# A change to a kernel

A Trainium2 kernel in raw Bass. Each change is traced through the code before it is run; then its result is given, and at the end why.

## The inputs

From the reference program:

~~~python
D_MODEL = 1024
BATCH = 1
SEQ = 512
DEPTH = 2
N_GROUPS = 4
GROUP = D_MODEL // N_GROUPS
CHUNK = 64
HGRN_HEADS = 4
GLA_HEADS = 4
GLA_KEY = GROUP // (2 * GLA_HEADS)
GLA_GATE_RANK = 16
GLA_GATE_NORM = 16.0
RWKV_HEADS = 4
RWKV_HEAD = GROUP // RWKV_HEADS
RWKV_DECAY_RANK = 64
RWKV_A_RANK = 64
RWKV_V_RANK = 32
RWKV_GATE_RANK = 160
RWKV_LNX_EPS = 64e-5
RET_HEADS = 4
RET_KEY = GROUP // RET_HEADS
ROPE_BASE = 10000.0
HGRN_COLS = (GROUP, GROUP, GROUP, GROUP)
GLA_COLS = (GLA_HEADS * GLA_KEY, GLA_HEADS * GLA_KEY, GROUP, GLA_GATE_RANK, GROUP)
RWKV_COLS = (GROUP, GROUP, GROUP, RWKV_DECAY_RANK, RWKV_A_RANK, RWKV_GATE_RANK)
RET_COLS = (GROUP, GROUP, GROUP, GROUP)
MIXER_COLS = (sum(HGRN_COLS), sum(GLA_COLS), sum(RWKV_COLS), sum(RET_COLS))
IN_COLS = sum(MIXER_COLS)
FFN_DENSE = 2816
N_EXPERTS = 8
TOP_K = 2
FFN_EXPERT = 1408
N_DENSE = (DEPTH + 1) // 2
N_MOE = DEPTH // 2
DN_ALPHA = (2.0 * DEPTH) ** 0.25
DN_BETA = (8.0 * DEPTH) ** -0.25
DEPTH_2 = 1
def setup_inputs(seed=0):
    out = dict(first_inputs(seed))
    for name, value in second_inputs(seed + 1).items():
        if name != "x":
            out[name + "_2"] = value
    return out
def setup_inputs(seed=0):
    import zlib
    import numpy as np
    out = dict(_drawn_inputs(seed))
    spreads = {}
    factors = {'hgrn_lb_logits': 2.89,
     'hgrn_norm_g': 21.505,
     'gla_gate_b': 3.937,
     'gla_norm_g': 18.705,
     'rwkv_w2': 3.565,
     'rwkv_a0': 3.14,
     'rwkv_k_k': 8.0,
     'rwkv_k_a': 5.276,
     'rwkv_r_k': 4.347,
     'rwkv_lnx_g': 28.781,
     'rwkv_lnx_b': 8.0,
     'rwkv_v0': 61.192,
     'conv_b_2': 2.984,
     'b_rg_2': 40.306,
     'b_ig_2': 22.272,
     'sinks_2': 4.179,
     'ffn2_post_g_2': 3.734,
     'rwkv_v1': 8.0,
     'rwkv_v2': 8.0}
    for name, (base, spread) in spreads.items():
        noise = np.random.default_rng([zlib.crc32(name.encode()), seed]).standard_normal(out[name].shape)
        drawn = base * np.exp(spread * noise) if base else spread * noise
        out[name] = jnp.asarray(drawn.astype(out[name].dtype))
    for name, factor in factors.items():
        out[name] = (out[name] * factor).astype(out[name].dtype)
    return out
~~~

## The kernel

This version passes the check below. Parts that the changes do not touch are left out, as marked.

~~~python
import numpy as np
import concourse.bass as bass
from concourse import mybir
F32 = mybir.dt.float32
I32 = mybir.dt.int32
U32 = mybir.dt.uint32
ACT = mybir.ActivationFunctionType
ALU = mybir.AluOpType
AX = mybir.AxisListType
P = 128
SEQ = 512
D = 1024
TT = SEQ // P
DT = D // P
HALF = 512
GROUP = 256
NHEAD = 4
HD = 64
LEVELS = 7
FU = 11
FPASS = FU * P
N_EXPERTS = 8
# ... lines 23 to 63 left out
FRING = 3
XR0 = 0
# ... lines 66 to 73 left out
CAP = 160
# ... lines 75 to 90 left out
NCF = sum(n for _, n in CF.values())
# ... lines 92 to 108 left out
class Signal:
    def __init__(self, nc, name):
        self.sem, self.base, self.sent = nc.alloc_semaphore(name), 0, 0
# ... lines 112 to 121 left out
    def wait(self):
        self.eng.wait_ge(*self.count.at(self.count.sent))
# ... lines 124 to 130 left out
        self.act = Steps(k.nc.scalar, k.sig("act_steps"))
    def sig(self, name):
        return self.k.sig(f"{self.name}_{name}")
# ... lines 134 to 145 left out
class HeadNorm(Part):
    def norm(self, O, SQ, gate, out, eps, small, center=False, gain=None, add=None):
        self.O, self.SQ, self.gate, self.out, self.eps, self.gain, self.add, self.center = O, SQ, gate, out, eps, gain, add, center
        SM, N = self.k.SM, TT * NHEAD
# ... lines 150 to 189 left out
class Linear(HeadNorm):
# ... lines 191 to 194 left out
        self.W, self.N = self.T * SEQ, self.hpt * HD
        self.V, self.DEC, self.VD = V, DEC, VD
        self.KT = KT.rearrange("p (c n) -> p c n", c=TT - 1)
        self.S = k.area(G_S, 2048)
# ... lines 199 to 204 left out
        nc, PS = self.nc, self.k.PS
# ... lines 206 to 209 left out
                mm = nc.tensor.transpose(PS[:, o:o + P], self.K[:, j * SEQ + c * P:j * SEQ + (c + 1) * P], self.k.cf("ident"))
# ... lines 211 to 229 left out
    def pe_state(self, c):
        nc, PS, N = self.nc, self.k.PS, self.N
# ... lines 232 to 237 left out
    def dve_state(self, c):
        nc, s, N, z = self.nc, self.dve, self.N, self.k.bank(0, GROUP)
# ... lines 240 to 266 left out
class Decay(Linear):
    def decay(self, l, q, key, D, op, before, Q, prod):
        k = self.k
        self.l, self.q, self.K, self.D, self.op, self.before = l, q, key, D, op, before
# ... lines 271 to 280 left out
    def halves(self, x, h):
# ... lines 282 to 328 left out
    def pe_level(self, l):
        nc, PS, h = self.nc, self.k.PS, 1 << l
# ... lines 331 to 337 left out
        for c in range(TT):
            for j in range(self.T):
                o = self.at(l) + (c * NHEAD + j * self.hpt) * 64
                cols = slice(j * SEQ + c * P, j * SEQ + (c + 1) * P)
# ... lines 342 to 375 left out
        S = self.S.rearrange("p (n i) -> p n i", i=P)
# ... lines 377 to 388 left out
        nc, PS = self.nc, self.k.PS
# ... lines 390 to 401 left out
class Hgrn(Decay):
    def __init__(self, k, l, before):
# ... lines 404 to 408 left out
        D = [f] + [k.area(at[i], 512 >> i) for i in range(LEVELS - 1)] + [dec]
# ... lines 410 to 454 left out
class Gla(Decay):
    def __init__(self, k, l, before):
        super().__init__(k, "gla")
        at = [G_D + 1024 - (1024 >> i) for i in range(LEVELS + 1)]
        D = [k.area(at[i], 512 >> i) for i in range(LEVELS + 1)]
# ... lines 460 to 484 left out
        s.link(nc.scalar.activation(self.g, self.g, ACT.Exp, scale=-1.0))
# ... lines 486 to 498 left out
        nc.scalar.activation(self.all_decays, self.all_decays, ACT.Exp, scale=1.0 / 16.0).then_inc(*self.d_ready.up())
# ... lines 500 to 604 left out
    def bank(self, b, n=HALF):
        return self.k.PS[:, R_PS + b * HALF:R_PS + b * HALF + n]
# ... lines 607 to 614 left out
        if (eng is nc.scalar or eng is nc.vector) and p in (4, 5) or eng is nc.tensor and p == 6:
# ... lines 616 to 746 left out
                mm = nc.tensor.transpose(self.bank(2 + j)[:, c * P:(c + 1) * P], heads, self.k.cf("ident"))
# ... lines 748 to 783 left out
        nc.scalar.activation(self.Bt, self.c, ACT.Exp, scale=-1.0).then_inc(*self.exps.up())
# ... lines 785 to 815 left out
class Rwkv(HeadNorm):
# ... lines 817 to 826 left out
        self.X = [x[:, h % 2 * SEQ:(h % 2 + 1) * SEQ].rearrange("p (c i) -> p c i", i=P) for h, x in enumerate((self.r, self.r, self.v, self.v))]
        self.tokens = [k.area(R_TOK + 1024 * i, TT, GROUP) for i in range(4)]
        self.PT, self.Y = self.r, self.v.rearrange("p (t n) -> p t n", n=GROUP)
# ... lines 830 to 844 left out
    def bank(self, b, n=HALF):
        return self.k.PS[:, R_PS + b * HALF:R_PS + b * HALF + n]
# ... lines 847 to 893 left out
                mm = nc.tensor.transpose(self.k.PS[:, o:o + P], self.turns[i][:, j * SEQ + c * P:j * SEQ + (c + 1) * P], self.k.cf("ident"))
# ... lines 895 to 931 left out
                mm = nc.tensor.transpose(self.bank(h)[:, c * P:(c + 1) * P], self.U[:, h, c, :], self.k.cf("ident"))
# ... lines 933 to 971 left out
        nc, PS = self.nc, self.k.PS
# ... lines 973 to 979 left out
    def pe_solved_queries(self):
        nc, PS = self.nc, self.k.PS
        AT = self.tokens[0]
# ... lines 983 to 988 left out
    def act_bare_values(self):
        nc = self.nc
        nc.scalar.wait_ge(*self.pre_mm.at(1))
        nc.scalar.activation(self.Y.rearrange("p c n -> p (c n)"), self.k.PS[:, R_PS + 2 * HALF:R_PS + 4 * HALF], ACT.Copy).then_inc(*self.yp_ready.up())
    def act_solved_queries(self):
        nc = self.nc
        nc.scalar.wait_ge(*self.pre_mm.at(3))
        nc.scalar.activation(self.PT, self.k.PS[:, R_PS:R_PS + 2 * HALF], ACT.Copy).then_inc(*self.yp_ready.up())
    def pe_u0(self):
        nc, PS = self.nc, self.k.PS
# ... lines 999 to 1004 left out
    def dve_u0(self):
        nc = self.nc
        nc.vector.wait_ge(*self.pre_mm.at(2))
        nc.vector.tensor_copy(self.U0.rearrange("p c n -> p (c n)"), self.k.PS[:, R_PS + 2 * HALF:R_PS + 4 * HALF]).then_inc(*self.u0_ready.up())
    def pe_scan_sa(self, c):
        nc = self.nc
        cols = lambda j: slice(j * SEQ + c * P, j * SEQ + (c + 1) * P)
# ... lines 1012 to 1060 left out
    def act_scan_out(self, c):
        nc = self.nc
        nc.scalar.wait_ge(*self.out_mm.at(c + 1))
        nc.scalar.activation(self.O[:, c, :], self.bank(2 + c % 2, GROUP), ACT.Copy).then_inc(*self.o_ready.up())
    def pe_gate(self):
        nc, PS = self.nc, self.k.PS
# ... lines 1067 to 1073 left out
    def pool_extra(self):
        pool, N = self.nc.gpsimd, TT * NHEAD
# ... lines 1076 to 1078 left out
        pool.tensor_tensor(flat(self.extra), flat(self.tokens[3]), self.bonus.unsqueeze(2).broadcast_to([P, N, HD]), ALU.mult).then_inc(*self.extra_ready.up())
# ... lines 1080 to 1085 left out
class Kernel:
    def __init__(self, nc, ap):
        self.nc, self.ap, self.counts, self.spare, self.made = nc, ap, {}, {}, 0
        self.rotary = nc.dram_tensor("rotary", (2, P, SEQ), F32, kind="Internal").ap()
        self.tokens = nc.dram_tensor("tokens", (SEQ, D), F32, kind="Internal").ap()
# ... lines 1091 to 1097 left out
        self.H = place("h_tok", TT * D).rearrange("p (t d) -> p t d", d=D)
# ... lines 1099 to 1105 left out
        self.XR = place("x_split", 2 * DT * SEQ, XR0, F32R).rearrange("p (s k t) -> p s k t", s=2, t=SEQ)
        self.HID = place("hidden_split", 2 * FU * SEQ, HID0, F32R).rearrange("p (s f t) -> p s f t", s=2, t=SEQ)
        self.GSPL = place("gate_up_split", FRING * 4 * D, GSPL0, F32R).rearrange("p (r s u k f) -> p r s (u k f)", r=FRING, s=2, u=2, f=P)
        self.DSPL = place("down_split", FRING * 2 * HALF, DSPL0, F32R).rearrange("p (r s n) -> p r s n", r=FRING, s=2)
        self.WSPL = [place(f"w_split{r}", 2 * DT * PW, WSP0 + r * 2 * DT * PW, F32R).rearrange("p (s n) -> p s n", s=2) for r in range(PSPL)]
        self.HIDS = place("hidden_slots_split", 2 * FU * CAP, HIDS0, F32R).rearrange("p (s f t) -> p s f t", s=2, t=CAP)
        self.XE = place("x_slots_split", 2 * DT * CAP, XE0, F32R).rearrange("p (k s t) -> p k s t", s=2, t=CAP)
        self.PSEL = place("pick", TT * CAP, PSEL0, F32R).rearrange("p (t n) -> p t n", n=CAP)
        self.PT = place("scatter", 2 * SEQ, PT0, F32R).rearrange("p (j t) -> p j t", t=SEQ)
        self.YE = place("y_slots_split", 4 * D, TT * D - self.arena_at, F32R).rearrange("p (s j d) -> p s j d", s=2, j=2)
# ... lines 1116 to 1121 left out
        self.PS = nc.alloc_psum_tensor("psum", [P, 8 * HALF], F32)
# ... lines 1123 to 1127 left out
    def sig(self, name):
        if name not in self.counts:
            if name not in self.spare and (self.made < MOST_SIGNALS or name.startswith(LASTING)):
                self.spare[name], self.made = Signal(self.nc, f"{name}_{self.made}"), self.made + 1
            self.counts[name] = self.spare.pop(name if name in self.spare else next(iter(self.spare)))
        return self.counts[name]
    def close(self):
        for name, s in list(self.counts.items()):
# ... lines 1136 to 1141 stand in the diff
    def par(self, l, name, i=0):
        a = PAR[name][0] + l * NPAR + i
        return self.PAR[:, a:a + 1]
    def bank(self, b, n=HALF):
        return self.PS[:, b * HALF:b * HALF + n]
    def first_units(self, gate, up, kind="ffn", n=2):
        def ahead(sp):
            for r in range(n):
                for u, w in enumerate((gate, up)):
                    sp.dma_start(self.GRAW[:, r, u * D:(u + 1) * D].rearrange("p (k f) -> p k f", k=DT),
# ... lines 1152 to 1163 left out
    def stage_ffn(self, passes, gate_w, up_w, down_w, factor):
        nc, H, XR, HID, TMP = self.nc, self.H, self.XR, self.HID, self.TMP
        GSPL, DSPL, GRAW, DRAW = self.GSPL, self.DSPL, self.GRAW, self.DRAW
        g_loaded = [self.sig(f"ffn_gate_up_loaded{r}") for r in range(FRING)]
        d_loaded = [self.sig(f"ffn_down_loaded{r}") for r in range(FRING)]
        g_hi, g_lo, d_hi, d_lo, g_mm, d_mm, silu_done, prod_done, hid_hi, hid_lo, sum_mm, acc_done = (self.sig(n) for n in (
            "ffn_gate_up_hi_ready", "ffn_gate_up_lo_ready", "ffn_down_hi_ready", "ffn_down_lo_ready", "ffn_gate_up_products", "ffn_down_products",
            "ffn_silu_done", "ffn_hidden_product_done", "ffn_hidden_hi_ready", "ffn_hidden_lo_ready", "ffn_half_summed", "ffn_sum_done"))
        G, N = passes * FU, passes * 2 * FU
        EARLY = 1
        def g_waits(eng, g, *counts):
            if g >= FRING:
                for c in counts:
                    eng.wait_ge(*c.at(g - FRING + 1))
        def split_waits(eng, g, *counts):
# ... lines 1179 to 1181 left out
        with nc.Block() as block:
            @block.sync
            def _(sp):
# ... lines 1185 to 1190 left out
                def load_d(n):
                    i, r = divmod(n, 2 * FU)
                    half, f = divmod(r, FU)
                    g_waits(sp, n, d_hi, d_lo)
                    sp.dma_start(DRAW[:, n % FRING, :], down_w(i)[f * P:(f + 1) * P, half * HALF:(half + 1) * HALF]).then_inc(*d_loaded[n % FRING].up(16))
# ... lines 1196 to 1205 left out
            def _(pe):
                def gate_up(g):
# ... lines 1208 to 1211 left out
                    elif g >= FU:
                        pe.wait_ge(*acc_done.at((g // FU) * 2 * TT))
# ... lines 1214 to 1221 left out
                def down(n):
                    i, r = divmod(n, 2 * FU)
                    half, f = divmod(r, FU)
# ... lines 1225 to 1227 left out
                    if half == 0:
                        pe.wait_ge(*hid_lo.at(g + 1))
                        if f == 0 and i > 0:
                            pe.wait_ge(*acc_done.at(i * 2 * TT - TT))
# ... lines 1232 to 1238 left out
                    mm.then_inc(*d_mm.up())
# ... lines 1240 to 1247 left out
            def _(act):
                def split_g(g):
                    r = g % FRING
                    act.wait_ge(*g_loaded[r].at(32 * (g // FRING + (r > 1))))
                    g_waits(act, g, g_mm)
                    nc.scalar.activation(GSPL[:, r, 0, :], GRAW[:, r, :], ACT.Copy).then_inc(*g_hi.up())
                def split_d(n):
                    r = n % FRING
                    act.wait_ge(*d_loaded[r].at(16 * (n // FRING + 1)))
                    g_waits(act, n, d_mm)
                    nc.scalar.activation(DSPL[:, r, 0, :], DRAW[:, r, :], ACT.Copy).then_inc(*d_hi.up())
                split_g(1)
                for i in range(passes):
                    for f in range(FU):
# ... lines 1262 to 1270 left out
                        if i > 0:
                            act.wait_ge(*d_mm.at(i * 2 * FU))
                        nc.scalar.activation(HID[:, 0, f, :], TMP[:, f % 2, :], ACT.Copy).then_inc(*hid_hi.up())
# ... lines 1274 to 1279 left out
            def _(dve):
                def split_g(g):
                    r = g % FRING
                    split_waits(dve, g, g_hi)
                    nc.vector.tensor_tensor(GSPL[:, r, 1, :], GRAW[:, r, :], GSPL[:, r, 0, :].bitcast(F32), ALU.subtract).then_inc(*g_lo.up())
                def split_d(n):
                    r = n % FRING
                    dve.wait_ge(*d_hi.at(n + 1))
                    nc.vector.tensor_tensor(DSPL[:, r, 1, :], DRAW[:, r, :], DSPL[:, r, 0, :].bitcast(F32), ALU.subtract).then_inc(*d_lo.up())
                def add(i, half):
                    dve.wait_ge(*d_mm.at(i * 2 * FU + (half + 1) * FU))
                    for t in range(TT):
                        y = H[:, t, half * HALF:(half + 1) * HALF]
                        b = self.bank(4 - 4 * half + t)
                        if i > 0:
                            ins = nc.vector.tensor_tensor(y, y, b, ALU.add)
                        elif factor == 0.0:
                            ins = nc.vector.tensor_copy(y, b)
                        else:
                            ins = nc.vector.scalar_tensor_tensor(y, y, factor, b, ALU.mult, ALU.add)
                        ins.then_inc(*acc_done.up())
                split_g(1)
                for i in range(passes):
                    for f in range(FU):
# ... lines 1304 to 1310 left out
                        nc.vector.tensor_tensor(HID[:, 1, f, :], TMP[:, f % 2, :], HID[:, 0, f, :].bitcast(F32), ALU.subtract).then_inc(*hid_lo.up())
# ... lines 1312 to 1322 left out
    def area(self, off, *dims):
        n = int(np.prod(dims))
        a = self.A[:, off:off + n]
        if len(dims) == 2:
            a = a.rearrange("p (a b) -> p a b", b=dims[1])
        elif len(dims) == 3:
            a = a.rearrange("p (a b c) -> p a b c", b=dims[1], c=dims[2])
        return a
# ... lines 1331 to 1354 left out
    def stage_to_feature(self, src, dst, scale=None, split=None, ahead=None, early=None):
        nc, PS = self.nc, self.PS
        turned, moved, parts = self.sig("turned_to_feature"), self.sig("feature_tile_copied"), self.sig("feature_tile_split")
        ident = self.cf("ident")
# ... lines 1359 to 1401 left out
    def stage_stream(self, w, pieces, units, raw_at, copy_out, parts=1, engines=2, row=None, shift=None, beside=None, ring=PSPL, banks=8, early=0):
        nc, XR, WSPL = self.nc, self.XR, self.WSPL
        loaded = [self.sig(f"w_piece_loaded{r}") for r in range(PRAW)]
        hi, lo, used, done, row_loaded = (self.sig(n) for n in ("w_piece_hi_ready", "w_piece_lo_ready", "w_piece_used", "projection_products", "gain_rows_loaded"))
# ... lines 1406 to 1570 left out
    def stage_mixers(self, l):
        nc = self.nc
        E = Retention(self)
        H = Hgrn(self, l, E)
        L = Gla(self, l, H)
        R = Rwkv(self, l)
# ... lines 1577 to 1874 left out
    def stage_router(self, router):
        nc, SM = self.nc, self.SM
        rw = self.area(0, DT, N_EXPERTS)
        lg, pr, top, idx, idf = self.area(64, TT, 8), self.area(96, TT, 8), self.area(128, TT, 8), self.area(160, TT, 8), self.area(192, TT, 8)
# ... lines 1879 to 1962 left out
    def stage_slots(self, ahead):
# ... lines 1964 to 1970 left out
        with nc.Block() as block:
# ... lines 1972 to 1977 left out
            def _(pool):
                pool.memset(self.area(XR0 + D, D), 0.0).then_inc(*cleared.up())
# ... lines 1980 to 1984 left out
            def _(dve):
# ... lines 1986 to 1997 left out
                s.link(nc.vector.tensor_reduce(mx, self.bank(1, 8), AX.X, ALU.max))
# ... lines 1999 to 2008 left out
            def _(pe):
                for n in ("gate_up_products", "down_products", "pick_turned", "gathered", "scattered"):
# ... lines 2011 to 2017 left out
    def stage_moe(self, gate_w, up_w, down_w):
        nc, H, HID, TMP, XE, PSEL, PT, YE = self.nc, self.H, self.HIDS, self.TMP, self.XE, self.PSEL, self.PT, self.YE
        GSPL, DSPL, GRAW, DRAW, SM = self.GSPL, self.DSPL, self.GRAW, self.DRAW, self.SM
        N, E, DU = CAP, N_EXPERTS, 2 * FU
# ... lines 2022 to 2024 left out
        rows, more = self.area(XR0, D), self.area(XR0 + D, D)
        idx = self.A[:, XR0 + 2 * D:XR0 + 2 * D + 2].bitcast(U32)
        idx_mm, idx_ready, asked, rows_loaded = (self.sig(n) for n in ("token_index_products", "token_indices_ready", "token_rows_asked", "moe_token_rows_loaded"))
        draw = [DRAW[:, r, :] if r < FRING else self.area(SLOT_TMP + (r - FRING) * HALF, HALF) for r in range(DRING)]
        g_mm, d_mm, halves = self.sig("moe_gate_up_products"), self.sig("moe_down_products"), self.sig("moe_part_sums_ready")
        (g_hi, g_lo, d_hi, d_lo, silu_done, prod_done, hid_hi, hid_lo, acc_done, pick_ready, pick_turned, pt_ready, gathered,
         x_hi, x_lo, y_hi, y_lo, scattered) = (self.sig("moe_" + n) for n in (
            "gate_up_hi_ready", "gate_up_lo_ready", "down_hi_ready", "down_lo_ready", "silu_done", "hidden_product_done", "hidden_hi_ready", "hidden_lo_ready",
            "sum_done", "pick_ready", "pick_turned", "scatter_matrix_ready", "gathered", "tokens_hi_ready", "tokens_lo_ready", "outputs_hi_ready", "outputs_lo_ready",
# ... lines 2034 to 2041 stand in the diff
            eng.wait_ge(c.sem, c.base + w * L + k)
        def passes(eng, body):
            nb = eng.value_load(self.NBI[0:1, 0:1], min_val=1, max_val=NBLK)
            with eng.Fori(0, nb) as b:
                with eng.Fori(0, E) as e:
                    body(b * E + e, e)
        with nc.Block() as block:
            @block.sync
            def _(sp):
                def load_g(w, e, f, k=0, ahead=0):
# ... lines 2052 to 2054 left out
                    for u, wt in enumerate((gate_w, up_w)):
                        sp.dma_start(GRAW[:, r, u * D:(u + 1) * D].rearrange("p (k f) -> p k f", k=DT),
                                     wt(e, ahead)[:, f * P:(f + 1) * P].rearrange("(k p) f -> p k f", p=P)).then_inc(g_loaded[r].sem, 16)
                def load_d(w, e, n):
                    half, f = divmod(n, FU)
                    for c in (d_hi, d_lo):
                        wait(sp, w, c, DU, before(n, DU, DRING))
                    sp.dma_start(draw[n % DRING], down_w(e)[f * P:(f + 1) * P, half * HALF:(half + 1) * HALF]).then_inc(d_loaded[n % DRING].sem, 16)
# ... lines 2063 to 2077 left out
                        body(b * E + e, e, e, 1)
                    with sp.Fori(E - 1, E) as e:
                        body(b * E + e, e, 0, 0)
            @block.tensor
            def _(pe):
                def gather():
                    ident = self.cf("ident")
                    for k, (b, o) in enumerate(XB):
# ... lines 2086 to 2095 stand in the diff
                    wait(pe, w, g_hi, FU, f + 1 + k * FU)
# ... lines 2097 to 2105 stand in the diff
                        for k8 in range(DT):
                            wt = [GSPL[:, r, s, (u * DT + k8) * P:(u * DT + k8 + 1) * P] for s in range(2)]
                            hi = lambda start, stop: nc.tensor.matmul(out, wt[0], XE[:, k8, :, :].rearrange("p s n -> p (s n)"), start=start, stop=stop)
                            lo = lambda: nc.tensor.matmul(out[:, N:2 * N], wt[1], XE[:, k8, 0, :], start=False, stop=False)
                            if k8 < DT - 1:
                                hi(k8 == 0, False)
                                lo()
                            else:
                                lo()
                                mm = hi(False, True)
                    mm.then_inc(g_mm.sem, 1)
                def down(w, n):
                    half, f = divmod(n, FU)
                    wait(pe, w, d_hi, DU, n + 1)
# ... lines 2120 to 2151 stand in the diff
                                                      start=j + s == 0, stop=j + s == 2)
                        mm.then_inc(scattered.sem, 1)
# ... lines 2154 to 2182 stand in the diff
                passes(pe, body)
            @block.gpsimd
            def _(pool):
                def fetch():
                    for j, x in enumerate((rows, more)):
                        n = P if j == 0 else N - P
                        pool.indirect_dma_start(x[0:n, :], None, self.tokens, bass.IndirectOffsetOnAxis(ap=idx[0:n, j:j + 1], axis=0)).then_inc(rows_loaded.sem, 16)
                def body(w, e):
                    wait(pool, w, idx_ready, 2, 4)
                    pool.sem_inc(asked.sem, 1)
                    fetch()
                pool.wait_ge(idx_ready.sem, idx_ready.base + 2)
# ... lines 2195 to 2197 left out
            def _(act):
                def split_g(w, f, k=0):
                    r = f % FRING
                    act.wait_ge(g_loaded[r].sem, g_loaded[r].base + 32 * (w * uses(FU, r) + f // FRING) + 32 * k * uses(FU, r))
                    wait(act, w, g_mm, FU, before(f, FU) + k * FU)
                    nc.scalar.activation(GSPL[:, r, 0, :], GRAW[:, r, :], ACT.Copy).then_inc(g_hi.sem, 1)
                def split_d(w, n):
                    r = n % DRING
                    act.wait_ge(d_loaded[r].sem, d_loaded[r].base + 16 * (w * uses(DU, r, DRING) + n // DRING + 1))
                    wait(act, w, d_mm, DU, before(n, DU))
# ... lines 2208 to 2244 stand in the diff
                act.wait_ge(gathered.sem, gathered.base + 1)
                for b in range(3):
                    tokens_hi(b)
                passes(act, body)
            @block.vector
            def _(dve):
                def split_g(w, f, k=0):
                    r = f % FRING
                    wait(dve, w, g_hi, FU, f + 1 + k * FU)
                    nc.vector.tensor_tensor(GSPL[:, r, 1, :], GRAW[:, r, :], GSPL[:, r, 0, :].bitcast(F32), ALU.subtract).then_inc(g_lo.sem, 1)
                def split_d(w, n):
                    r = n % FRING
                    wait(dve, w, d_hi, DU, n + 1)
                    nc.vector.tensor_tensor(DSPL[:, r, 1, :], draw[n % DRING], DSPL[:, r, 0, :].bitcast(F32), ALU.subtract).then_inc(d_lo.sem, 1)
# ... lines 2259 to 2278 stand in the diff
                    wait(dve, w, scattered, 2 * TT, n + 1)
                    wait(dve, w, acc_done, 2 * TT, n)
                    nc.vector.scalar_tensor_tensor(y, self.bank(SBANK[n]), gates[:, t, bass.ds(e, 1)], y, ALU.mult, ALU.add).then_inc(acc_done.sem, 1)
                def body(w, e):
                    for f in range(FU):
                        if 1 < f < FU - 1:
                            split_g(w, f + 1)
                        split_d(w, f)
                        wait(dve, w, g_mm, FU, f + 1)
                        wait(dve, w, hid_lo, FU, f - 1)
                        nc.vector.tensor_reduce(TMP[:, f % 2, 0:2 * N].rearrange("p (u n) -> p u n", u=2),
                                                self.PS[:, 2 * (f % 2) * HALF:(2 * (f % 2) + 2) * HALF].rearrange("p (u c) -> p u c", u=2)[:, :, 0:2 * N]
                                                .rearrange("p u (s n) -> p u n s", s=2), AX.X, ALU.add).then_inc(halves.sem, 1)
                        wait(dve, w, silu_done, FU, f + 1)
# ... lines 2293 to 2329 stand in the diff
        loaded, copied = self.sig("inputs_loaded"), self.sig("residual_added")
        with nc.Block() as block:
            @block.sync
            def _(sp):
                sp.dma_start(self.PAR[:, 0:64], ap["par2"]).then_inc(*loaded.up(16))
                sp.wait_ge(*loaded.at(16))
            @block.vector
# ... lines 2337 to 2339 left out
    def root_mean_square(self, dve, s, x, junk, ss, n, eps, var_ready, root_ready, factor=1.0):
        nc = self.nc
        s.link(nc.vector.tensor_tensor(junk, x, x, ALU.mult))
        s.link(nc.vector.tensor_reduce(ss, junk, AX.X, ALU.add))
# ... lines 2344 to 2348 left out
    def norm_factor(self, dve, s, ss, sums, var_ready, root_ready, nth, factor=1.0):
        nc = self.nc
        dve.wait_ge(*sums.at(nth * TT))
        nc.vector.tensor_scalar(ss, ss, 1.0 / D, RMS_EPS, ALU.mult, ALU.add).then_inc(*var_ready.up())
# ... lines 2353 to 2359 left out
    def stage_pre_norm(self):
# ... lines 2361 to 2364 left out
        with nc.Block() as block:
            @block.scalar
            def _(act):
# ... lines 2368 to 2372 left out
                for t in (1, 3):
                    nc.scalar.activation(H[:, t, :], X2[:, t, :], ACT.Copy, scale=ss[:, t:t + 1]).then_inc(*normed.up())
# ... lines 2375 to 2382 left out
    def stage_post_norm(self, row, factor, early=None):
# ... lines 2384 to 2388 left out
        with nc.Block() as block:
# ... lines 2390 to 2401 left out
            def _(act):
# ... lines 2403 to 2406 left out
                if early is not None:
# ... lines 2408 to 2415 left out
                    for t in (1, 3):
                        nc.scalar.activation(H[:, t, :], X2[:, t, :], ACT.Copy, scale=ss2[:, t:t + 1]).then_inc(*normed.up())
# ... lines 2418 to 2436 left out
        nc, ap, PS = self.nc, self.ap, self.PS
# ... lines 2438 to 2533 left out
    def stage_attention(self, YT, ra):
        nc, ap, PS = self.nc, self.ap, self.PS
        q, k = self.ft(L2Q, 4), self.ft(L2K, 2)
        V = self.area(TOK0, TT, P)
        HG, NU = QH // 2, 2 * TT
        S = [self.area(14336 + 1024 * i, HG, 256) for i in range(2)]
        PT = [self.area(16384 + 1024 * i, HG * 256) for i in range(2)]
# ... lines 2541 to 2543 left out
        loaded, step, mms, p_in, p_out, turned, pt_ready, o_mm, o_ready, var_ready, root_ready, y_mm, y_ready = (self.sig(n) for n in (
# ... lines 2545 to 2576 left out
                            mm = nc.tensor.transpose(PS[:, o:o + P], S[u % 2][:, slot(h), b * P:(b + 1) * P], self.cf("ident"))
# ... lines 2578 to 2589 left out
                        mm = nc.tensor.transpose(PS[:, 2048 + j * HALF + t * P:2048 + j * HALF + (t + 1) * P], O[:, t, j * P:(j + 1) * P], self.cf("ident"))
# ... lines 2591 to 2674 left out
    def block_two(self):
# ... lines 2676 to 2679 left out
        YT = self.area(TOK0 + 512, DT, SEQ)
# ... lines 2681 to 2691 left out
        self.stage_to_feature(H, None, scale=col(PRE_MIX), split=self.XR, early=early)
# ... lines 2693 to 2695 left out
        self.stage_split(YT, ahead=self.first_pieces(ap["w_o_2"][0], OUT_PIECES, FT0))
# ... lines 2697 to 2701 left out
def shape_constants():
    ar = np.arange(P)
    j, i = ar[:, None], ar[None, :]
    cf = np.zeros((P, NCF), np.float32)
# ... lines 2706 to 2786 left out
~~~

## The check

Each version is built for the chip and then run in the instruction-level simulator with its race detector on. The run must end, and the outputs must be finite and agree with the reference within bounds. A version can fail by a data race, a semaphore race, a deadlock, NaN or inf, wrong values, a read of memory that it has not written, or a refusal by the build. The simulator fills memory that was never written with NaN and refuses most reads of bytes that still belong to an earlier tile.

## Change 1, to the kernel above

~~~diff
--- before.py
+++ after.py
@@ -1136,6 +1136,9 @@
             s.base, s.sent = s.base + s.sent, 0
             if not name.startswith(LASTING):
                 self.spare[name] = self.counts.pop(name)
+    def retire(self, *names):
+        for name in names:
+            del self.counts[name]
     def cf(self, name):
         a, n = CF[name]
         return self.CF[:, a:a + n]
@@ -2034,8 +2037,13 @@
             "scattered"))
         uses = lambda L, r, ring=FRING: len(range(r, L, ring))
         TILES = (0, N - P)
-        SBANK = (4, 5, 2, 3, 4, 5, 6, 7)
-        XB = [(k // 3, (k % 3) * N) for k in range(DT)]
+        SBANK = (6, 7, 4, 5, 6, 7, 4, 5)
+        XB = [(5 + k // 3, (k % 3) * N) for k in range(DT)]
+        YBANK = (4, 2)
+        AT = 2 * N
+        YT = [self.area(XR0 + 2 * D + 16 + half * 4 * N, 4, N) for half in range(2)]
+        yt_ready, y_turned = (self.sig(n) for n in ("turned_outputs_summed", "outputs_turned"))
+        pt_step = self.sig("scatter_matrix_steps")
         def before(f, L, ring=FRING):
             return f - ring + 1 if f >= ring else max(u for u in range(L) if u % ring == f % ring) - L + 1
         def wait(eng, w, c, L, k):
@@ -2086,10 +2094,12 @@
                         nc.tensor.transpose(self.bank(b)[:, o:o + P], rows[:, k * P:(k + 1) * P], ident)
                         mm = nc.tensor.matmul(self.bank(b)[:, o + P:o + N], more[:, k * P:(k + 1) * P], ident[:, 0:N - P], start=True, stop=True)
                     mm.then_inc(gathered.sem, 1)
-                def indices():
+                def indices(w, f):
+                    if f > 0:
+                        wait(pe, w, pick_ready, 1, 2)
                     for j, (s0, n) in enumerate(((0, P), (P, N - P))):
                         for t in range(TT):
-                            mm = nc.tensor.matmul(self.bank(6)[0:n, j:j + 1], PSEL[:, t, s0:s0 + n].bitcast(F32), self.cf("token")[:, t:t + 1],
+                            mm = nc.tensor.matmul(self.bank(2 * (f % 2))[0:n, AT + j:AT + j + 1], PSEL[:, t, s0:s0 + n].bitcast(F32), self.cf("token")[:, t:t + 1],
                                                   start=t == 0, stop=t == TT - 1)
                     mm.then_inc(idx_mm.sem, 1)
                 def gate_up(w, f, k=0):
@@ -2097,9 +2107,20 @@
                     wait(pe, w, g_lo, FU, f + 1 + k * FU)
                     if f >= 2:
                         wait(pe, w, halves, FU, f - 1)
+                        if 3 <= f < 7:
+                            wait(pe, w, pt_ready, TT, f - 2)
+                        if f == 10:
+                            wait(pe, w, idx_ready, 2, 4)
                     else:
                         wait(pe, w, x_lo, 3, 3 + 3 * k)
-                        wait(pe, w, acc_done, 2 * TT, -TT + k * 2 * TT)
+                        if f == 0:
+                            wait(pe, w, yt_ready, 2, 2 * k)
+                        else:
+                            wait(pe, w, y_lo, 2, 0)
+                    if 1 <= f <= TT:
+                        turn_pick(w, f - 1)
+                    if f == 8:
+                        indices(w, f)
                     r = f % FRING
                     for u in range(2):
                         out = self.bank(2 * (f % 2) + u, 2 * N)
@@ -2120,32 +2141,42 @@
                     wait(pe, w, d_lo, DU, n + 1)
                     if half == 0:
                         wait(pe, w, hid_lo, FU, f + 1)
-                    if f == 0:
-                        wait(pe, w, acc_done, 2 * TT, 0)
-                        if half == 1:
-                            wait(pe, w, pt_ready, 2, 2)
+                        if f == 0:
+                            wait(pe, w, acc_done, 2 * TT, 0)
+                    elif f == 0:
+                        wait(pe, w, halves, FU, FU)
+                    for j in range(4):
+                        wt = [DSPL[:, n % FRING, s, j * P:(j + 1) * P] for s in range(2)]
+                        out = self.bank(4 - 4 * half + j, 2 * N)
+                        hi = lambda start, stop: nc.tensor.matmul(out, wt[0], HID[:, :, f, :], start=start, stop=stop)
+                        lo = lambda: nc.tensor.matmul(out[:, N:2 * N], wt[1], HID[:, 0, f, :], start=False, stop=False)
+                        if f < FU - 1:
+                            hi(f == 0, False)
+                            mm = lo()
+                        else:
+                            lo()
+                            mm = hi(False, True)
+                    mm.then_inc(d_mm.sem, 1)
+                def turn_pick(w, t):
                     for j, s0 in enumerate(TILES):
-                        x = [HID[:, s, f, s0:s0 + P] for s in range(2)]
-                        wt = [DSPL[:, n % FRING, s, :] for s in range(2)]
-                        out = self.bank(4 + 2 * half + j)
-                        nc.tensor.matmul(out, x[0], wt[0], start=f == 0, stop=False)
-                        nc.tensor.matmul(out, x[0], wt[1], start=False, stop=False)
-                        mm = nc.tensor.matmul(out, x[1], wt[0], start=False, stop=f == FU - 1)
-                    mm.then_inc(d_mm.sem, 1)
-                def turn_pick(w):
-                    wait(pe, w, acc_done, 2 * TT, 0)
+                        mm = nc.tensor.transpose(self.bank(2 * ((t + 1) % 2) + j)[:, AT:AT + P], PSEL[:, t, s0:s0 + P].bitcast(F32), self.cf("ident"))
+                    mm.then_inc(pick_turned.sem, 1)
+                def turn_outputs(w, half):
+                    wait(pe, w, yt_ready, 2, half + 1)
+                    if half == 0:
+                        wait(pe, w, x_lo, 3, 4)
                     for j, s0 in enumerate(TILES):
-                        for t in range(TT):
-                            mm = nc.tensor.transpose(self.bank(6 + j)[:, t * P:(t + 1) * P], PSEL[:, t, s0:s0 + P].bitcast(F32), self.cf("ident"))
-                        mm.then_inc(pick_turned.sem, 1)
+                        for i in range(4):
+                            mm = nc.tensor.transpose(self.bank(YBANK[half] + j)[:, i * P:(i + 1) * P], YT[half][:, i, s0:s0 + P], self.cf("ident"))
+                    mm.then_inc(y_turned.sem, 1)
                 def scatter(w, half):
                     wait(pe, w, y_lo, 2, half + 1)
+                    wait(pe, w, pt_ready, TT, TT)
+                    wait(pe, w, x_lo, 3, 6)
                     for t in range(TT):
                         n = half * TT + t
-                        if n in (4, 5):
+                        if half == 1:
                             wait(pe, w, acc_done, 2 * TT, n - 3)
-                        if n in (2, 3):
-                            wait(pe, w, x_lo, 3, 6)
                         for j in range(2):
                             for s in range(2):
                                 mm = nc.tensor.matmul(self.bank(SBANK[n]), PT[:, j, t * P:(t + 1) * P], YE[:, s, j, half * HALF:(half + 1) * HALF],
@@ -2154,29 +2185,26 @@
                 def body(w, e):
                     for f in range(1, FU):
                         gate_up(w, f)
-                        if f == 2:
-                            turn_pick(w)
                         if f >= 2:
                             down(w, f - 2)
-                        if f == 7:
-                            wait(pe, w, pick_ready, 1, 2)
-                            wait(pe, w, pt_ready, 2, 1)
-                            indices()
                     down(w, FU - 2)
                     down(w, FU - 1)
-                    wait(pe, w, rows_loaded, 32, 64)
-                    wait(pe, w, halves, FU, FU)
-                    gather()
                     for f in range(FU):
                         down(w, FU + f)
+                        if f == 2:
+                            wait(pe, w, rows_loaded, 32, 64)
+                            wait(pe, w, yt_ready, 2, 1)
+                            gather()
                         if f == 6:
-                            scatter(w, 0)
+                            turn_outputs(w, 0)
+                    scatter(w, 0)
+                    turn_outputs(w, 1)
                     gate_up(w, 0, 1)
                     scatter(w, 1)
                 pe.wait_ge(pick_ready.sem, pick_ready.base + 1)
-                indices()
+                indices(0, 0)
                 for _ in range(40):
-                    nc.tensor.matmul(self.bank(7, P), self.cf("ident"), self.cf("ident"), start=True, stop=True)
+                    nc.tensor.matmul(self.bank(4, P), self.cf("ident"), self.cf("ident"), start=True, stop=True)
                 pe.wait_ge(rows_loaded.sem, rows_loaded.base + 32)
                 gather()
                 gate_up(0, 0)
@@ -2208,37 +2236,42 @@
                     nc.scalar.activation(DSPL[:, n % FRING, 0, :], draw[r], ACT.Copy).then_inc(d_hi.sem, 1)
                 def tokens_hi(b):
                     n = min(3, DT - 3 * b)
-                    nc.scalar.activation(XE[:, 3 * b:3 * b + n, 0, :], self.bank(b, n * N).rearrange("p (k n) -> p k n", n=N), ACT.Copy).then_inc(x_hi.sem, 1)
+                    nc.scalar.activation(XE[:, 3 * b:3 * b + n, 0, :], self.bank(5 + b, n * N).rearrange("p (k n) -> p k n", n=N), ACT.Copy).then_inc(x_hi.sem, 1)
                 def outputs_hi(w, half):
-                    wait(act, w, d_mm, DU, (half + 1) * FU)
+                    wait(act, w, y_turned, 2, half + 1)
                     wait(act, w, scattered, 2 * TT, 0)
-                    nc.scalar.activation(YE[:, 0, :, half * HALF:(half + 1) * HALF], self.PS[:, (4 + 2 * half) * HALF:(6 + 2 * half) * HALF].rearrange("p (j n) -> p j n", n=HALF),
+                    nc.scalar.activation(YE[:, 0, :, half * HALF:(half + 1) * HALF], self.PS[:, YBANK[half] * HALF:(YBANK[half] + 2) * HALF].rearrange("p (j n) -> p j n", n=HALF),
                                          ACT.Copy).then_inc(y_hi.sem, 1)
                 def body(w, e):
                     split_d(w, 0)
                     for f in range(FU):
                         wait(act, w, halves, FU, f + 1)
                         nc.scalar.activation(TMP[:, f % 2, 0:N], TMP[:, f % 2, 0:N], ACT.Silu).then_inc(silu_done.sem, 1)
+                        if 1 <= f <= TT:
+                            t, b = f - 1, 2 * (f % 2)
+                            wait(act, w, pick_turned, TT, t + 1)
+                            wait(act, w, scattered, 2 * TT, 0)
+                            cols = slice(t * P, (t + 1) * P)
+                            nc.scalar.activation(PT[:, 0, cols], self.bank(b)[:, AT:AT + P], ACT.Copy).then_inc(pt_step.sem, 1)
+                            nc.scalar.activation(PT[:, 1, cols], self.bank(b + 1)[:, AT:AT + P], ACT.Copy, scale=self.cf("tail")).then_inc(pt_ready.sem, 1)
                         wait(act, w, prod_done, FU, f + 1)
                         wait(act, w, d_mm, DU, 0)
                         nc.scalar.activation(HID[:, 0, f, :], TMP[:, f % 2, 0:N], ACT.Copy).then_inc(hid_hi.sem, 1)
                         if f + 3 < FU:
                             split_g(w, f + 3)
                         split_d(w, f + 1)
-                        if f in (4, 6):
-                            j = f // 2 - 2
-                            wait(act, w, pick_turned, 2, j + 1)
-                            nc.scalar.activation(PT[:, j, :], self.bank(6 + j), ACT.Copy, scale=self.cf("tail") if j else 1.0).then_inc(pt_ready.sem, 1)
                     split_d(w, FU + 1)
                     split_d(w, FU + 2)
-                    outputs_hi(w, 0)
-                    wait(act, w, gathered, 1, 2)
                     for f in range(3, FU):
-                        if f < 6:
+                        split_d(w, FU + f)
+                        if f == 3:
+                            wait(act, w, gathered, 1, 2)
+                        if f in (3, 4, 5):
                             tokens_hi(f - 3)
-                        split_d(w, FU + f)
-                        if f in (5, 7, 9):
-                            split_g(w, f // 2 - 2, 1)
+                        if f in (6, 7, 8):
+                            split_g(w, f - 6, 1)
+                        if f == 8:
+                            outputs_hi(w, 0)
                     outputs_hi(w, 1)
                 for f in range(FRING):
                     split_g(0, f)
@@ -2259,20 +2292,26 @@
                 def tokens_lo(w, b, k=0):
                     wait(dve, w, x_hi, 3, b + 1 + 3 * k)
                     n = min(3, DT - 3 * b)
-                    nc.vector.tensor_tensor(XE[:, 3 * b:3 * b + n, 1, :], self.bank(b, n * N).rearrange("p (k n) -> p k n", n=N),
+                    nc.vector.tensor_tensor(XE[:, 3 * b:3 * b + n, 1, :], self.bank(5 + b, n * N).rearrange("p (k n) -> p k n", n=N),
                                             XE[:, 3 * b:3 * b + n, 0, :].bitcast(F32), ALU.subtract).then_inc(x_lo.sem, 1)
                 def outputs_lo(w, half):
                     wait(dve, w, y_hi, 2, half + 1)
                     cols = slice(half * HALF, (half + 1) * HALF)
-                    nc.vector.tensor_tensor(YE[:, 1, :, cols], self.PS[:, (4 + 2 * half) * HALF:(6 + 2 * half) * HALF].rearrange("p (j n) -> p j n", n=HALF),
+                    nc.vector.tensor_tensor(YE[:, 1, :, cols], self.PS[:, YBANK[half] * HALF:(YBANK[half] + 2) * HALF].rearrange("p (j n) -> p j n", n=HALF),
                                             YE[:, 0, :, cols].bitcast(F32), ALU.subtract).then_inc(y_lo.sem, 1)
                 def pick(at):
                     for t in range(TT):
                         ins = nc.vector.tensor_scalar(PSEL[:, t, :], self.IOTA, self.SVW[:, t, bass.ds(at, 1)], None, ALU.is_equal)
                     ins.then_inc(pick_ready.sem, 1)
-                def indices():
-                    nc.vector.tensor_copy(idx[:, 0:1], self.bank(6)[:, 0:1]).then_inc(idx_ready.sem, 1)
-                    nc.vector.tensor_copy(idx[0:N - P, 1:2], self.bank(6)[0:N - P, 1:2]).then_inc(idx_ready.sem, 1)
+                def indices(f):
+                    b = self.bank(2 * (f % 2))
+                    nc.vector.tensor_copy(idx[:, 0:1], b[:, AT:AT + 1]).then_inc(idx_ready.sem, 1)
+                    nc.vector.tensor_copy(idx[0:N - P, 1:2], b[0:N - P, AT + 1:AT + 2]).then_inc(idx_ready.sem, 1)
+                def turned_sums(w, half):
+                    wait(dve, w, d_mm, DU, (half + 1) * FU)
+                    b = 4 - 4 * half
+                    nc.vector.tensor_reduce(YT[half], self.PS[:, b * HALF:(b + 4) * HALF].rearrange("p (i c) -> p i c", i=4)[:, :, 0:2 * N]
+                                            .rearrange("p i (s n) -> p i n s", s=2), AX.X, ALU.add).then_inc(yt_ready.sem, 1)
                 def add(w, e, n):
                     half, t = divmod(n, TT)
                     y = H[:, t, half * HALF:(half + 1) * HALF]
@@ -2293,37 +2332,39 @@
                         nc.vector.tensor_tensor(TMP[:, f % 2, 0:N], TMP[:, f % 2, 0:N], TMP[:, f % 2, N:2 * N], ALU.mult).then_inc(prod_done.sem, 1)
                         wait(dve, w, hid_hi, FU, f + 1)
                         nc.vector.tensor_tensor(HID[:, 1, f, :], TMP[:, f % 2, 0:N], HID[:, 0, f, :].bitcast(F32), ALU.subtract).then_inc(hid_lo.sem, 1)
-                        if f == 3:
-                            wait(dve, w, pick_turned, 2, 2)
+                        if f == 5:
+                            wait(dve, w, pick_turned, TT, TT)
                             pick(w + 1)
-                        if f == 7:
+                        if f == 8:
                             wait(dve, w, idx_mm, 1, 2)
-                            indices()
+                            indices(f)
                     split_d(w, FU)
                     split_d(w, FU + 1)
                     split_d(w, FU + 2)
-                    outputs_lo(w, 0)
+                    turned_sums(w, 0)
                     for f in range(3, FU):
-                        if f < 6:
+                        split_d(w, FU + f)
+                        if f in (3, 4, 5):
                             tokens_lo(w, f - 3, 1)
-                        split_d(w, FU + f)
-                        if f in (6, 8):
-                            split_g(w, f // 8, 1)
-                        if f >= FU - 2:
-                            add(w, e, 2 * (f - FU + 2))
-                            add(w, e, 2 * (f - FU + 2) + 1)
+                        if f in (6, 7, 8):
+                            split_g(w, f - 6, 1)
+                        if f == 8:
+                            outputs_lo(w, 0)
+                    turned_sums(w, 1)
+                    for n in range(TT):
+                        add(w, e, n)
                     outputs_lo(w, 1)
-                    split_g(w, 2, 1)
                     for n in range(TT, 2 * TT):
                         add(w, e, n)
                 pick(0)
                 dve.wait_ge(idx_mm.sem, idx_mm.base + 1)
-                indices()
+                indices(0)
                 for f in range(FRING):
                     split_g(0, f)
                 for b in range(3):
                     tokens_lo(0, b)
                 passes(dve, body)
+        self.retire("token_index_products", "token_indices_ready", "token_rows_asked", "turned_outputs_summed", "outputs_turned", "scatter_matrix_steps")
         self.close()
     def stage_begin_two(self):
         nc, ap = self.nc, self.ap
~~~

### Trace

1. Hunks in order.
 - `retire` deletes names from `counts`.
 - Constants: SBANK (6,7,4,5,6,7,4,5), XB banks 5 to 7, YBANK (4,2), AT=320, two YT buffers at XR0+2064 and XR0+2704 (640 columns each), three new signals.
 - PE: `indices(w, f)` moves to bank 2*(f%2), column 320; `gate_up` gains waits, `turn_pick` and `indices`.
 - PE: `down` becomes weight-stationary into banks 4..7 (half 0) and 0..3 (half 1); `turn_outputs` is new; `scatter` and the body are reordered.
 - ACT: `tokens_hi` reads banks 5+b, `outputs_hi` reads YBANK, PT copies go per t.
 - DVE: the matching reads, `turned_sums`, new pick and index trips.
 - At the end, `retire` of six names.

2. Shapes. N=160, so gate/up fills columns 0..319, a turned pick 320..447, an index 320..321: within 512. `down`'s `out` is 320 columns in one bank. Its moving operand is `HID[:, :, f, :]`, [128,2,160], with s stepping FU*CAP; the output is flat [128,320]. Both hold 320 elements, and every later dim is an element step inside the partition, so the hardware form is legal. Whether the builder insists on equal ranks is not shown.

3. Arithmetic of `down`. Columns 0..159 sum w_hi·x_hi; 160..319 sum w_hi·x_lo plus w_lo·x_hi. Trip f=0: `hi(True)` starts the whole bank, then `lo()` accumulates. Middle trips accumulate. f=10: `lo()`, then `hi(False, True)`, which carries the increment. Each j has its own bank, so no start clears another open sum. `turned_sums` reads b=4 for half 0 and b=0 for half 1, matching `4 - 4 * half + j`, and reduces over s into [128,4,160]. The transposes put slots on partitions: tiles 0..127 and 32..159. PT[:,1] is still scaled by `tail`, as the old j=1 copy was. Values agree.

4. Does sharing a bank with the turned pick lose it? `turn_pick(w, f-1)` runs before `gate_up(f)`'s first start. The Trainium skill's PSUM page says a start clears bits, not data, over the bank, so columns 320..447 keep their values. The index sums for j=0 finish before j=1 starts, and both finish before gate/up starts. Nothing accumulates there afterwards.

5. Bank clash on the turned pick. f=1: PE writes banks 2,3; ACT reads after `halves` reaches f+1, which follows `g_mm`, so PE has left that bank and DVE's reduce is over. `gate_up(3)` waits pt_ready 4w+1 (t=0), `gate_up(6)` waits 4w+4 (t=3). The increment sits on the second of ACT's two copies; ScalarE's queue is strict FIFO. DVE meanwhile waits `hid_hi`, which comes after ACT's copies. Each reuse has its wait.

6. Index trip, f=8. PE waits pick_ready w+2, made by DVE at f=5 after pick_turned 4w+4, hence after `turn_pick(3)`, the last reader of the old PSEL. `gate_up(8)` has waited halves 11w+7, so bank 0 from f=6 is read. DVE copies after idx_mm w+2; the next writer of bank 0 is f=10, which waits idx_ready 2w+4: two initial increments plus two per pass. Initially, bank 0 is read before the fetch that `rows_loaded` waits for, and `gate_up(0,0)` follows that. No writer gets ahead.

7. Second half. `down` half 1, f=0, waits halves 11w+11, so banks 0..3 are free of the gate/up reduces; PT and index reads ended before gate_up(6) and (10). `turned_sums(0)` gives yt_ready 2w+1; `gather` waits for that before writing banks 5,6,7. `turn_outputs(0)` writes 4,5 after x_lo 3w+4, which is `tokens_lo(0)`, the last reader of bank 5. `scatter(0)` writes 6,7,4,5 after x_lo 3w+6 and y_lo 2w+1, so tokens in 6,7 and outputs in 4,5 are read. These hold.

8. Tail of the pass. `turn_outputs(1)` waits yt_ready 2w+2 and writes banks 2,3; `gate_up(0,1)` waits the same count and writes 0,1. ACT and DVE read 2,3 in order through y_hi. Next `gate_up(1)` waits y_lo 2(w+1) before writing 2,3. `scatter(1)` n=4 waits acc_done 8w+1, that is add(0) on bank 6; n=7 waits 8w+4 on bank 5. Next `down` f=0 waits all adds. The old `acc_done` wait in gate_up is no longer needed: adds use banks 4..7 only.

9. Does the order cycle? DVE runs `turned_sums(1)`, adds 0..3, `outputs_lo(1)`, adds 4..7. PE runs scatter(0), turn_outputs(1), gate_up(0,1), scatter(1). scatter(0) needs y_lo 2w+1 from DVE's f=8, which needs ACT's `outputs_hi(0)` at f=8, which needs PE's f=6, which needs d_lo through FU+6, split by DVE at its f=6. PE downs 7 and 8 use splits issued before those waits. gate_up(0,1) needs split_g(0), done at f=6 on both engines. At ACT f=3, `gathered` needs PE's f=2, whose splits were issued earlier. At DVE f=8, the index wait needs only PE's gate_up(8). No cycle in the printed queues.

10. The sync queue's order is left out. Asking now follows f=8 rather than f=7; split_g(2,1) on ACT comes one down split sooner. Whether sync holds a needed load behind either is not printed.

11. SBUF reuse. PT writes wait scattered 8w, so earlier scatter reads are over. YE writes wait the same. YT[0] is rewritten only after the next pass's downs, later in PE order than its transposes. XE is rewritten after `gathered`, after all that pass's gate_ups. idx is rewritten after idx_mm, issued after PE consumed the prior rows. DVE writes every YT byte before PE reads it. What else lies at XR0+2064..3343 is fixed by left-out offsets.

12. Signals. All six retired names were taken in this stage, so `del` finds them. Raw increments leave `sent` at 0, so their bases would be stale; retiring keeps them from reuse. The spare pool loses six; if MOST_SIGNALS were reached and the pool ran dry, `next(iter(...))` would fail the build. That limit is not printed. `pt_step` is incremented and never waited on, which harms nothing.

13. Weighing. No fault stands in the printed lines. Remaining risks are unseen: arena layout, the sync queue, the signal budget and operand rank. The riskiest new access is the turned pick inside gate/up's banks, closed by `wait(pe, w, pt_ready, TT, f - 2)`. The forecast is a pass.

Verdict before the run: it passes the check (chance of passing: 80 in 100).

### Result

The version passed the check. It also gave the right result on a Trainium2 chip.

## Why change 1 passed

A near version failed with a data race:

~~~text
PsumBankConflict: PSUM bank conflict (core 0): DVE READ(psum) and the earlier PE WRITE(psum) both use PSUM bank 2, partitions 0-31, and nothing orders them: the earlier instruction is PE instruction #6298 and engine DVE is only synchronized with PE instructions through #6297.
Prior Instruction I-11408 :  PE Matmult out=[dt.float32@psum_set+1344:[[4096, 128], [1, 128]]] in=[dt.float32@const_sb_51_set:[[150, 128], [1, 128]], dt.float32@pick_64_set:[[640, 128], [1, 128]]] start_tensor_calc=True stop_tensor_calc=True is_transpose=True tile_size=(128, 128) tile_position=(0, 0) 
[cut]
~~~

From that version to this one (the hunks that bear on the fault; 4 others are left out):

~~~diff
--- before.py
+++ after.py
@@ -2092,5 +2095,7 @@
                         mm = nc.tensor.matmul(self.bank(b)[:, o + P:o + N], more[:, k * P:(k + 1) * P], ident[:, 0:N - P], start=True, stop=True)
                     mm.then_inc(gathered.sem, 1)
-                def indices(f):
+                def indices(w, f):
+                    if f > 0:
+                        wait(pe, w, pick_ready, 1, 2)
                     for j, (s0, n) in enumerate(((0, P), (P, N - P))):
                         for t in range(TT):
@@ -2113,4 +2118,8 @@
                         else:
                             wait(pe, w, y_lo, 2, 0)
+                    if 1 <= f <= TT:
+                        turn_pick(w, f - 1)
+                    if f == 8:
+                        indices(w, f)
                     r = f % FRING
                     for u in range(2):
@@ -2177,9 +2186,4 @@
                     for f in range(1, FU):
                         gate_up(w, f)
-                        if f <= TT:
-                            turn_pick(w, f - 1)
-                        if f == 8:
-                            wait(pe, w, pick_ready, 1, 2)
-                            indices(f)
                         if f >= 2:
                             down(w, f - 2)
~~~

The easiest place to break is bank sharing. `turn_pick` writes columns 320 to 447 of the banks that `gate_up(f)` fills in columns 0 to 319, and the only wait on PE ahead of DVE's `tensor_reduce` of those banks is `wait(dve, w, g_mm, FU, f + 1)`. The lines that keep it right are `if 1 <= f <= TT:` / `turn_pick(w, f - 1)` inside `gate_up`, ahead of its matmuls. The `g_mm` increment sits on the later matmul, so it also covers the transposes. The `indices(w, f)` call at f == 8 is placed the same way.

The near version issued `turn_pick` in `body`, after `gate_up(w, f)`. Its message shows a transpose of `pick` writing psum offset 1344, which is 2*512 + 320: bank 2, the first of `turn_pick`'s banks at odd f. That is PE #6298, while DVE is synchronized only through #6297, likely the matmul that carries `g_mm`; the DVE read is likely the reduce.

Disjoint columns do not help. The rule is in the message and on the Trainium skill's PSUM page: two engines on one bank and quadrant must be ordered. By the page the near version could collide on a chip too, if the two accesses overlap in time; it was not run there.

The trace in hindsight. The forecast was right. Steps 4 and 5 decided it: step 4 says that `turn_pick(w, f-1)` "runs before" the first start of `gate_up(f)`, and step 5 that after `g_mm` "PE has left that bank". Together they state the order that the near version lacked. As its riskiest point the last step named the wait on `pt_ready` before bank reuse, a neighbouring hazard in the same banks, rather than the place of `turn_pick` itself.



Steps 2, 10, 11 and 12 left operand rank, the sync queue, the arena offsets and the signal limit open, because their lines or rules are not printed. The passing check settles those four for the simulator and the builder, and the right result on a chip bears them out there.

To carry over. To carry over, when a change puts a second PE result into spare columns of a PSUM bank that another engine reads in the same quadrant, check that a matmul or an explicit drain carrying an increment the reader awaits, directly or through another engine's wait, is issued after every PE write to that bank and quadrant, except those that wait for that read; disjoint columns do not separate the engines.
